# A change to a kernel

A Trainium2 kernel in raw Bass. Each change is traced through the code before it is run; then its result is given, and at the end why.

## The inputs

From the reference program:

~~~python
D_MODEL = 1024
BATCH = 1
SEQ = 512
DEPTH = 1
DEC_BATCH = 8
DEC_SEQ = 1
PAST_LEN = 4096
PAGE_SIZE = 128
HEAD_DIM = 64
N_HEADS_TOTAL = D_MODEL // HEAD_DIM
N_ATT_HEADS = N_HEADS_TOTAL // 2
N_RWKV_HEADS = N_HEADS_TOTAL - N_ATT_HEADS
ATT_WIDTH = N_ATT_HEADS * HEAD_DIM
RWKV_WIDTH = N_RWKV_HEADS * HEAD_DIM
DIL_PATTERNS = ((128, 1), (512, 4), (2048, 16))
MAX_WIN = max(w for w, _ in DIL_PATTERNS)
Q_BLOCK = 128
DECAY_LORA = max(32, int(round(1.8 * D_MODEL ** 0.5 / 32.0)) * 32)
AAA_LORA = max(32, int(round(1.8 * D_MODEL ** 0.5 / 32.0)) * 32)
GATE_LORA = max(32, int(round(0.6 * D_MODEL ** 0.8 / 32.0)) * 32)
D_FF = 256 * int(round(8 * D_MODEL / 3 / 256))
CONV_W = 3
LN_EPS = 1e-5
GN_EPS = 64e-5
ALPHA = (2.0 * DEPTH) ** 0.25
BETA = (8.0 * DEPTH) ** -0.25
RW_SPLITS = (RWKV_WIDTH, 2 * RWKV_WIDTH, 3 * RWKV_WIDTH, 3 * RWKV_WIDTH + DECAY_LORA, 3 * RWKV_WIDTH + DECAY_LORA + AAA_LORA)
IN_COLS = 3 * ATT_WIDTH + RW_COLS
~~~

The reference program's inputs, by name, type and shape:

~~~text
x_prompt: float32 [1, 512, 1024]
x_sample: float32 [8, 1, 1024]
cache_k_win: float32 [1, 8, 2048, 8, 64]
cache_v_win: float32 [1, 8, 2048, 8, 64]
state_shift: float32 [1, 8, 1024]
state_wkv: float32 [1, 8, 8, 64, 64]
state_conv: float32 [1, 8, 2, 2816]
w_in: float32 [1, 1024, 3360]
mu_shift: float32 [1, 1824]
w0: float32 [1, 512]
w_lora_up: float32 [1, 64, 512]
a0: float32 [1, 512]
a_lora_up: float32 [1, 64, 512]
g_lora_up: float32 [1, 160, 512]
k_k: float32 [1, 512]
k_a: float32 [1, 512]
r_k: float32 [1, 8, 64]
gn_w: float32 [1, 512]
gn_b: float32 [1, 512]
w_out: float32 [1, 1024, 1024]
ln1_g: float32 [1, 1024]
ln1_b: float32 [1, 1024]
w_ffn_in: float32 [1, 1024, 5632]
conv_w: float32 [1, 3, 2816]
conv_b: float32 [1, 2816]
w_ffn_out: float32 [1, 2816, 1024]
ln2_g: float32 [1, 1024]
ln2_b: float32 [1, 1024]
~~~

## The kernel

This version passes the check below. Parts that the changes do not touch are left out, as marked.

~~~python
import math
from contextlib import ExitStack
import numpy as np
import concourse.bass as bass
from concourse import mybir
F32 = mybir.dt.float32
F32R = mybir.dt.float32r
ALU = mybir.AluOpType
ACT = mybir.ActivationFunctionType
AX = mybir.AxisListType.X
P = 128
D = 1024
T = 512
B = 8
HD = 64
H = 8
AW = H * HD
# ... lines 18 to 22 left out
TB = T // P
CC = AW // P
XC = T + 2 * B
XH = XC // 2
# ... lines 27 to 31 left out
DEC = math.exp(-0.5)
# ... lines 33 to 37 left out
J_KK, J_R, J_K, J_V = (3 + i * CC for i in range(4))
# ... lines 39 to 42 left out
S_DOWN = S_FF + 2 * FT
N_SLOTS = S_DOWN + 3 * KT
NPAR = N_RW + 7 * CC + 4 * KT + 4 * FT + 2 + 4
# ... lines 46 to 52 stand in the diff
C_KK = C_A0 + CC
C_KA = C_KK + CC
C_RK = C_KA + CC
# ... lines 56 to 63 left out
C_EPS = C_CB + FT
C_QUAD = C_EPS + 2
def slot_plan():
    plan = [(s, 0, KT, True, True) for s in range(S_DOWN)]
    for m in range(KT):
        for i, (a, b) in enumerate(DOWN):
            plan.append((S_DOWN + m, a, b - a, i == 0, i == len(DOWN) - 1))
    return plan
def shape_constants():
    i = np.arange(P)
    c = {}
    c["ident"] = np.eye(P, dtype=np.float32)
# ... lines 76 to 88 stand in the diff
    c["dist"] = dist.astype(np.float32)
    c["lcount"] = np.where(n > 0, np.log(np.maximum(n, 1)), NEG).astype(np.float32)
    far = np.full((NSB, P), -1)
# ... lines 92 to 97 left out
    sb = np.where(far >= 0, np.log(np.maximum(m, 1)) - slope[:, None, None] * far, NEG)
# ... lines 99 to 103 left out
def layer(nc, a):
# ... lines 105 to 107 left out
    def sem(name):
        return perm.enter_context(nc.semaphore(name))
    def sb(stack, name, shape, dt=F32):
        return stack.enter_context(nc.sbuf_tensor(name, shape, dt))
    banks = perm.enter_context(nc.psum_tensor("banks", [P, 8, 512], F32))
# ... lines 113 to 115 left out
    ident = sb(perm, "ident", [P, P])
# ... lines 117 to 119 left out
    mixa_lo = sb(perm, "mixa_lo", [P, CC, TC], F32R)
    def col(k):
        return par[:, k:k + 1]
# ... lines 123 to 130 stand in the diff
    pa = ExitStack()
    x_hi = sb(pa, "x_hi", [P, KT, XC], F32R)
# ... lines 133 to 135 left out
    dist = sb(pa, "dist", [P, T])
    lcount = sb(pa, "lcount", [P, T])
# ... lines 138 to 144 left out
    kv = sb(pa, "kv", [P, NKV, NSB * AW])
    srow = sb(pa, "srow", [B, 3 * AW])
    qs = sb(pa, "qs", [P, AW])
    sscore = sb(pa, "sscore", [P, NSB, B * H])
    sprob = sb(pa, "sprob", [P, NSB, B * H])
    ssoft = qs[0:B * H, 0:NSB * P]
    sbias = sb(pa, "sbias", [B * H, NSB * P])
# ... lines 152 to 163 stand in the diff
    ssa = sb(pb, "ssa", [P, 2, 32])
    gath = sb(pb, "gath", [P, CC, 6, B])
    sixr = sb(pb, "sixr", [6 * B, AW])
    yrow = sb(pb, "yrow", [B, AW])
    swk = w_raw[:, :, :].rearrange("p a n -> p (a n)").rearrange("p (v k) -> p v k", k=HD)
# ... lines 169 to 186 stand in the diff
    mixb_lo = sb(pb3, "mixb_lo", [P, CC, TC], F32R)
    sq = sb(pb3, "sq", [P, 2, XC])
# ... lines 189 to 191 left out
    pb.close()
    mixer.close()
# ... lines 194 to 257 left out
    outs = sem("outs")
# ... lines 259 to 269 left out
    ends_in = sem("ends_in")
    ends_done = sem("ends_done")
# ... lines 272 to 289 left out
    edec_done = sem("edec_done")
    qb_done = sem("qb_done")
    vt_ps = sem("vt_ps")
    vt_done = sem("vt_done")
    bt_ps = sem("bt_ps")
    bt_done = sem("bt_done")
    sc_ps = sem("sc_ps")
    sc_done = sem("sc_done")
    xt_done = sem("xt_done")
    x0_ps = sem("x0_ps")
    x0_done = sem("x0_done")
    p_ps = sem("p_ps")
# ... lines 302 to 316 stand in the diff
    gn_v = sem("gn_v")
    gn_r = sem("gn_r")
# ... lines 319 to 353 left out
        def own(signal):
            count[signal.name] = count.get(signal.name, 0) + 1
            engine.wait_ge(signal, count[signal.name])
# ... lines 357 to 361 left out
    def _(sp):
        def weights(s):
            _, _, n, _, _ = plan[s]
# ... lines 365 to 368 left out
        def cache(i):
            src, off = (a["ck"], AW) if i < B else (a["cv"], 2 * AW)
# ... lines 371 to 379 left out
            rows = src[b].rearrange("r h d -> r (h d)")
            sp.dma_start(kv[:, r, 0:AW], rows[PAST - P:PAST, :]).then_inc(kv_landed[r], 16)
            sp.dma_start(kv[0:96, r, AW:2 * AW], rows[PAST - 512:PAST - 128:4, :]).then_inc(kv_landed[r], 16)
            sp.dma_start(kv[0:96, r, 2 * AW:3 * AW], rows[0:PAST - 512:16, :]).then_inc(kv_landed[r], 16)
            sp.dma_start(kv[96:97, r, AW:2 * AW], srow[b:b + 1, off:off + AW]).then_inc(kv_landed[r], 16)
        weights(0)
        weights(1)
        for n, t in (("ident", ident), ("par", par), ("head_sum", head_sum), ("head_mean", head_mean),
# ... lines 388 to 390 left out
            sp.dma_start(t[:], a[n]).then_inc(const_landed, 16)
        sp.dma_start(a["shift_out"], a["x_last"]).then_inc(outs, 16)
        for s in range(2, N_IN):
            weights(s)
            if s == FIRST_TICK + 2:
                for i in range(NKV):
                    cache(i)
                sp.dma_start(a["att_out"], att[:, CC:3 * CC, :]).then_inc(outs, 16)
            if s >= FIRST_TICK + 5:
                cache(s - FIRST_TICK - 5 + NKV)
        sp.wait_ge(a_pv, UNITS)
        sp.dma_start(pt[:, 0, :], a["own_head"]).then_inc(s_own_landed, 16)
        for i in range(N_IN - FIRST_TICK - 5 + NKV, 2 * B):
            cache(i)
        sp.wait_ge(w_hi_ready, N_IN)
        sp.wait_ge(w_lo_ready, N_IN)
        for v in range(2):
            sp.dma_start(swk[64 * v:64 * v + 64], a["swkv"][:, 32 * v:32 * v + 32, :]).then_inc(wkv_landed, 16)
        sp.wait_ge(ga_row, 1)
        for v in range(2):
            for q in range(6):
                if q == 3:
                    continue
                sp.dma_start(svec[64 * v:64 * v + 64, q, :],
                             sixr[q * B:q * B + B, :].rearrange("b (h k) -> b h k", k=HD)).then_inc(sv_landed, 16)
            sp.dma_start(sval[64 * v:64 * v + 64, :],
                         sixr[3 * B:4 * B, :].rearrange("b (h k) -> b h k", k=HD)[:, :, 32 * v:32 * v + 32])\
                .then_inc(sv_landed, 16)
        sp.wait_ge(sw_a, 6)
        for v in range(2):
            sp.dma_start(a["swkv_out"][:, 32 * v:32 * v + 32, :], swk[64 * v:64 * v + 64]).then_inc(state_left, 16)
        sp.wait_ge(sw_y, 1)
# ... lines 423 to 430 stand in the diff
        sp.wait_ge(gn_lo, CC)
        sp.wait_ge(outs, 48)
        sp.dma_start(z[:, :, :], a["xc"]).then_inc(z_landed, 16)
        sp.dma_start(cstate[:, :, :], a["cstate"]).then_inc(z_landed, 16)
        for s in range(N_IN + 2, N_SLOTS):
            weights(s)
        sp.wait_ge(tail_done, FT)
        sp.dma_start(a["conv_out"], tail[:, :, :]).then_inc(outs, 16)
        for m in range(KT):
            sp.wait_ge(ln_o, KT + m + 1)
            sp.dma_start(a["y_out"][:, m, :], z[:, m, :]).then_inc(outs, 16)
        sp.wait_ge(outs, 16 * (4 + KT))
    @block.gpsimd
    def _(pool):
        own = settled(pool)
        def w_low(s):
            n = plan[s][2]
            pool.wait_ge(w_hi_ready, s + 1)
            pool.tensor_tensor(w_lo[:, s % 2, 0:n * P], w_raw[:, s % 2, 0:n * P],
                               w_hi[:, s % 2, 0:n * P].bitcast(F32), ALU.subtract).then_inc(w_lo_ready, 1)
# ... lines 451 to 457 left out
        def products(b):
# ... lines 459 to 461 left out
            rows = kv[:, r, :].rearrange("p (t n) -> p t n", t=NSB)
# ... lines 463 to 498 left out
    def _(ac):
        own = settled(ac)
# ... lines 501 to 583 left out
        ac.activation(ssoft[:, :], ssoft[:, :], ACT.Exp, bias=sstat[:, 0:1], accum_out=sstat[:, 1:2]).then_inc(s_exp, 1)
        own(s_exp)
        ac.wait_ge(rw_ready, N_RW)
        ac.activation(rw[0:64, J_WA, :], rw[0:64, J_WA, :], ACT.Tanh).then_inc(lo_act, 1)
        own(lo_act)
        ac.activation(rw[:, J_G:J_G + 2, :], rw[:, J_G:J_G + 2, :], ACT.Sigmoid).then_inc(lo_act, 1)
        own(lo_act)
        ac.wait_ge(slot_used, N_IN)
        ac.wait_ge(outs, 32)
        for c in range(CC):
            for i, (dst, bias) in enumerate(((yy, C_W0), (aa, C_A0))):
                g = 2 * c + i
                ac.wait_ge(lora_ps, g + 1)
                ac.activation(dst[:, c, :].rearrange("p (a b) -> p a b", a=2), bank2(g)[:, :, 0:XH], ACT.Sigmoid,
                              bias=col(bias + c)).then_inc(lora_out, 1)
                own(lora_out)
        for tb in range(TB):
            ac.wait_ge(vt_ps, tb + 1)
            ac.activation(vt[:, tb, :], banks[:, 6, :], ACT.Copy).then_inc(vt_done, 1)
# ... lines 603 to 607 left out
        for c in range(CC):
# ... lines 609 to 611 left out
            ac.activation(tmp[:, 0, :], rw[:, J_KK + c, :], ACT.Square).then_inc(kk_sq, 1)
            own(kk_sq)
            ac.wait_ge(kk_cl, c + 1)
            ac.activation(tmp[:, 1, :], tmp[:, 1, :], ACT.Sqrt).then_inc(kk_rt, 1)
            own(kk_rt)
# ... lines 617 to 625 stand in the diff
        ac.wait_ge(s_sum, 1)
# ... lines 627 to 686 stand in the diff
                ac.wait_ge(gn_v, c - 1)
            ac.activation(sq[:, c % 2, :], yy[:, c, :], ACT.Square).then_inc(gn_q, 1)
            own(gn_q)
        def gn_root(c):
            ac.wait_ge(gn_v, c + 1)
            ac.activation(sd[:, c % 2, :].rearrange("p (a b) -> p a b", a=2), banks[:, 6:8, 0:XH], ACT.Sqrt,
                          bias=col(C_EPS + 1)).then_inc(gn_r, 1)
            own(gn_r)
        def gn_high(c):
            ac.wait_ge(gn_o, c + 1)
            ac.activation(mixb_hi[:, c, 0:T], yy[:, c, 0:T], ACT.Copy).then_inc(gn_hi, 1)
            own(gn_hi)
            ac.activation(mixb_hi[:, c, T:TC], yy[:, c, T + 1:XC:2], ACT.Copy).then_inc(gn_hi, 1)
# ... lines 700 to 713 left out
        def norm_act(k):
# ... lines 715 to 722 left out
            ac.activation(lsd[:, :].rearrange("p (a b) -> p a b", a=2), banks[:, 6:8, 0:TH], ACT.Sqrt,
                          bias=col(C_EPS)).then_inc(ln_r, 1)
            own(ln_r)
            if k == 0:
                for c in range(KT):
                    ac.wait_ge(ln_o, c + 1)
                    ac.activation(x1_hi[:, c, :], z[:, c, :], ACT.Copy).then_inc(ln_hi, 1)
# ... lines 730 to 756 left out
    def _(ve):
        own = settled(ve)
        chain = [0]
        def link(ins):
            chain[0] += 1
            ins.then_inc(dve, 1)
            ve.wait_ge(dve, chain[0])
        def tt(out, a0, a1, op):
            return ve.tensor_tensor(out, a0, a1, op)
        def stt(out, a0, s, a1, op0, op1):
            return ve.scalar_tensor_tensor(out, a0, s, a1, op0, op1)
# ... lines 768 to 794 left out
        def norm(q):
# ... lines 796 to 799 left out
            tt(onrm[:, :].rearrange("p (h d) -> p h d", d=HD), banks[:, 6, :].rearrange("p (h d) -> p h d", d=HD),
               rinv[:, q * H:(q + 1) * H].unsqueeze(2).broadcast_to([P, H, HD]), ALU.mult).then_inc(a_norm, 1)
            own(a_norm)
        def mix_lo(q):
            ve.wait_ge(a_mix_hi, q + 1)
            tt(mixa_lo[:, :, q * P:q * P + P], banks[:, 6, :].rearrange("p (c t) -> p c t", c=CC),
               mixa_hi[:, :, q * P:q * P + P].bitcast(F32), ALU.subtract).then_inc(a_mix_lo, 1)
# ... lines 807 to 835 left out
        def own_heads(g):
            ve.wait_ge(s_own_landed, 16)
            ve.wait_ge(s_pv, 4 * g + 4)
            tt(sw[:, g, :], banks[:, 7, :], pt[:, 0, :], ALU.mult).then_inc(s_own, 1)
            own(s_own)
        ve.wait_ge(slot_used, N_IN)
        ve.wait_ge(outs, 32)
        ve.tensor_copy(gath[:, :, 3, :], rw[:, J_V:J_V + CC, T + 1:XC:2]).then_inc(ga_done, 1)
# ... lines 844 to 849 stand in the diff
            ve.tensor_scalar(kk, k, col(C_KK + c), None, ALU.mult).then_inc(kk_in, 1)
            own(kk_in)
# ... lines 852 to 854 left out
            link(ve.tensor_scalar(tmp[:, 2, :], aa[:, c, :], col(C_KA + c), onemka[:, c:c + 1], ALU.mult, ALU.add))
            link(tt(k, k, tmp[:, 2, :], ALU.mult))
            stt(tmp[:, 2, :], r, col(C_RK + c), k, ALU.mult, ALU.mult).then_inc(bo_in, 1)
            own(bo_in)
            ve.wait_ge(kk_ps, c + 1)
# ... lines 860 to 868 stand in the diff
            tt(aa[:, c, :], kk, aa[:, c, :], ALU.mult).then_inc(kk_done, 1)
            own(kk_done)
            ve.wait_ge(bo_ps, c + 1)
            ve.wait_ge(vt_done, TB)
            tt(v.rearrange("p (a b) -> p a b", a=2), banks[:, 2 * (c % 2):2 * (c % 2) + 2, 0:XH],
# ... lines 874 to 876 left out
                own_heads(c // 2)
        for q, src in ((0, rw[:, J_R:J_R + CC]), (1, yy), (2, rw[:, J_K:J_K + CC]), (4, rw[:, J_KK:J_KK + CC]),
# ... lines 879 to 972 stand in the diff
                    own(sw_sa)
                if n == 2 and l == 1:
# ... lines 975 to 988 stand in the diff
            tt(y2, y2, banks[:, 4:6, 0:XH], ALU.subtract).then_inc(gn_c, 1)
            own(gn_c)
        def gn_scale(c):
            ve.wait_ge(gn_r, c + 1)
            link(ve.reciprocal(rsd[:, :], sd[:, c % 2, :]))
            link(tt(yy[:, c, :], yy[:, c, :], rsd[:, :], ALU.mult))
            link(stt(yy[:, c, :], yy[:, c, :], col(C_GW + c), rw[:, J_V + c, :], ALU.mult, ALU.add))
            ve.wait_ge(gate_ps, c + 1)
            y2 = yy[:, c, :].rearrange("p (a b) -> p a b", a=2)
            tt(y2, y2, bank2(c)[:, :, 0:XH], ALU.mult).then_inc(gn_o, 1)
# ... lines 999 to 1014 left out
        def residual(k, o, c):
            ve.wait_ge(slot_used, done(o))
            z2 = z[:, c, :].rearrange("p (a b) -> p a b", a=2)
            stt(z2, z2, ALPHA, bank2(o)[:, :, 0:TH], ALU.mult, ALU.add).then_inc(z_ready, 1)
            own(z_ready)
        def norm_dve(k):
            ve.wait_ge(ln_m, k + 1)
            for c in range(KT):
                z2 = z[:, c, :].rearrange("p (a b) -> p a b", a=2)
                tt(z2, z2, banks[:, 4:6, 0:TH], ALU.subtract).then_inc(ln_c, 1)
# ... lines 1025 to 1073 left out
    def _(pe):
        def product(s, hi, lo, width, free, beside=None):
            o, k0, n, first, last = plan[s]
# ... lines 1077 to 1090 left out
        def mm(out, l, r, start=True, stop=True):
            return pe.matmul(out, l, r, start=start, stop=stop)
# ... lines 1093 to 1108 left out
        def scores(u):
            q, h = divmod(u, H)
            lo, n = 64 * (h % 2), (q + 1) * P
# ... lines 1112 to 1222 left out
        for c in range(CC):
            ins = pe.transpose(banks[0:6 * B, 6, c * P:(c + 1) * P], gath[:, c, :, :].rearrange("p q b -> p (q b)"),
                               ident[:, :])
        ins.then_inc(ga_ps, 1)
        pe.wait_ge(s_own, 2)
        for g in range(2):
            for c in range(CC):
                ins = mm(banks[:, 7, c * B + 4 * g:c * B + 4 * g + 4], sw[:, g, c * P:(c + 1) * P],
                         par[:, C_QUAD:C_QUAD + 4])
# ... lines 1232 to 1258 stand in the diff
                    pe.wait_ge(x0_done, 2 * n + g + 1)
                else:
# ... lines 1261 to 1337 stand in the diff
        pe.wait_ge(d_done, 2 * (NLEV - 1) * TB)
# ... lines 1339 to 1350 stand in the diff
            for half in range(2):
                ins = mm(banks[:, 4 + half, 0:XH], head_mean[:, :], yy[:, c, half * XH:(half + 1) * XH])
# ... lines 1353 to 1360 left out
        def gate(c):
            if c >= 2:
                pe.wait_ge(gn_o, c - 1)
            for half in range(2):
                o, hs = bank2(c)[:, half, 0:XH], slice(half * XH, (half + 1) * XH)
# ... lines 1366 to 1438 left out
def kernel(**inputs):
# ... lines 1440 to 1456 left out
    rows = [mu_tiles] + [w[n].reshape(-1, P) for n in
# ... lines 1458 to 1490 left out
    new = slice(T + 1, XC, 2)
# ... lines 1492 to 1498 left out
~~~

## The check

Each version is built for the chip and then run in the instruction-level simulator with its race detector on. The run must end, and the outputs must be finite and agree with the reference within bounds. A version can fail by a data race, a semaphore race, a deadlock, NaN or inf, wrong values, a read of memory that it has not written, or a refusal by the build. The simulator fills memory that was never written with NaN and refuses most reads of bytes that still belong to an earlier tile.

## Change 1, to the kernel above

~~~diff
--- before.py
+++ after.py
@@ -46,7 +46,9 @@
 NSB = 3
 NKV = 3
 UNITS = TB * H
-NLEV = 7
+CH = 64
+NCH = T // CH
+NLEV = 6
 C_MU = 0
 C_W0 = C_MU + N_RW
 C_A0 = C_W0 + CC
@@ -76,13 +78,16 @@
     c["head_sum"] = (i[:, None] // HD == i[None, :] // HD).astype(np.float32)
     c["head_mean"] = c["head_sum"] / HD
     c["all_mean"] = np.full((P, P), 1.0 / D, np.float32)
-    lev = np.zeros((P, NLEV, P), np.float32)
+    k, t = i % CH, np.arange(CH)
+    lev = np.zeros((P, NLEV + 1, CH), np.float32)
     for l in range(NLEV):
-        t, s = i[:, None] >> l, i[None, :] >> l
-        lev[:, l] = (t % 2 == 1) & (s == t - 1)
-    lev[:, 0] = lev[:, 0].T.copy()
+        row, at = k[:, None] >> l, t[None, :] >> l
+        if l == 0:
+            row, at = at, row
+        lev[:, l] = (row % 2 == 1) & (at == row - 1)
+    lev[:, NLEV] = k[:, None] == t[None, :]
     c["level"] = lev
-    before, upto = i[:, None] < i[None, :], i[:, None] <= i[None, :]
+    before, upto = k[:, None] < t[None, :], k[:, None] <= t[None, :]
     c["causal"] = np.concatenate([before, upto, before, upto], 1).astype(np.float32)
     dist = (T - P) + i[:, None] - np.arange(T)[None, :]
     n = (dist >= 0) * ((dist <= 128) * 1 + (dist % 4 == 0) * 1 + (dist % 16 == 0) * 1)
@@ -123,8 +128,8 @@
     mixer = ExitStack()
     head_sum = sb(mixer, "head_sum", [P, P])
     head_mean = sb(mixer, "head_mean", [P, P])
-    level = sb(mixer, "level", [P, NLEV, P])
-    causal = sb(mixer, "causal", [P, 4 * P])
+    level = sb(mixer, "level", [P, NLEV + 1, CH])
+    causal = sb(mixer, "causal", [P, 4 * CH])
     rw = sb(mixer, "rw", [P, N_RW + CC, XC])
     low_up = sb(mixer, "low_up", [P, AW])
     gate_up = sb(mixer, "gate_up", [P, 2, AW])
@@ -152,12 +157,12 @@
     sstat = sb(pa, "sstat", [B * H, 4])
     pa.close()
     pb = ExitStack()
-    cum = sb(pb, "cum", [P, CC, TB, P + 1])
+    cum = sb(pb, "cum", [P, CC, NCH, CH + 1])
     aa = sb(pb, "aa", [P, CC, XC])
     yy = sb(pb, "yy", [P, CC, XC])
     vt = sb(pb, "vt", [P, TB, AW])
-    refs = sb(pb, "refs", [P, 2, CC * TB])
-    ends = sb(pb, "ends", [P, 2, CC * TB])
+    refs = sb(pb, "refs", [P, CC, NCH])
+    dec = sb(pb, "dec", [P, CC, NCH])
     swt = sb(pb, "swt", [P, 32, HD])
     svec = sb(pb, "svec", [P, 6, HD])
     sval = sb(pb, "sval", [P, 32])
@@ -169,18 +174,22 @@
     pb1 = ExitStack()
     tmp = sb(pb1, "tmp", [P, 3, XC])
     onemka = sb(pb1, "onemka", [P, CC])
-    ones = sb(pb1, "ones", [P, P])
+    ones = sb(pb1, "ones", [P, NCH * (CH + 1)])
     pb1.close()
     pb2 = ExitStack()
-    edec = sb(pb2, "edec", [P, 2, CC, P + 1])
-    ms = sb(pb2, "ms", [P, 2, H, 4 * P])
-    xx = sb(pb2, "xx", [P, H, 2, P])
-    xf = sb(pb2, "xf", [P, H, P])
-    pm = sb(pb2, "pm", [P, H, P])
-    btok = sb(pb2, "btok", [P, 2, AW])
-    nr = sb(pb2, "nr", [P, 2, AW // 2])
-    uu = sb(pb2, "uu", [P, AW])
-    st = sb(pb2, "st", [P, 2, CC * HD])
+    edec = sb(pb2, "edec", [P, 2, 2, NCH, CH + 1])
+    ms = sb(pb2, "ms", [P, 2, H, 4 * CH])
+    xx = sb(pb2, "xx", [P, H, 2, CH])
+    xf = sb(pb2, "xf", [P, H, CH])
+    pm = sb(pb2, "pm", [P, H, CH])
+    rhs2 = sb(pb2, "rhs2", [P, H, 2 * HD])
+    atok = sb(pb2, "atok", [P, AW])
+    ktok = sb(pb2, "ktok", [P, AW])
+    nwu = sb(pb2, "nwu", [P, H, 2 * HD])
+    mt = sb(pb2, "mt", [P, 2, CC * HD])
+    nv = sb(pb2, "nv", [P, 2, CC * HD])
+    snew = sb(pb2, "snew", [P, CC * HD])
+    st = sb(pb2, "st", [P, NCH + 1, CC * HD])
     pb2.close()
     pb3 = ExitStack()
     mixb_hi = sb(pb3, "mixb_hi", [P, CC, TC], F32R)
@@ -302,15 +311,19 @@
     p_done = sem("p_done")
     d_ps = sem("d_ps")
     d_done = sem("d_done")
-    r_ps = sem("r_ps")
-    r_done = sem("r_done")
-    u_ps = sem("u_ps")
-    u_done = sem("u_done")
-    y_ps = sem("y_ps")
-    y_done = sem("y_done")
-    st_ps = sem("st_ps")
+    b1_ps = sem("b1_ps")
+    b1_done = sem("b1_done")
+    wu_ps = sem("wu_ps")
+    wu_done = sem("wu_done")
+    mr_ps = sem("mr_ps")
+    mr_done = sem("mr_done")
+    ny_ps = sem("ny_ps")
+    nv_done = sem("nv_done")
+    y0_done = sem("y0_done")
+    ch_ps = sem("ch_ps")
     st_done = sem("st_done")
-    st_zero = sem("st_zero")
+    yi_ps = sem("yi_ps")
+    yi_done = sem("yi_done")
     gn_m = sem("gn_m")
     gn_c = sem("gn_c")
     gn_q = sem("gn_q")
@@ -423,8 +436,8 @@
         for v in range(2):
             sp.dma_start(yrow[:, :].rearrange("b (h k) -> b h k", k=HD)[:, :, 32 * v:32 * v + 32],
                          ssa[64 * v:64 * v + 64, 1, :]).then_inc(y_landed, 16)
-        sp.wait_ge(st_done, TB)
-        sp.dma_start(a["wkv_out"], st[:, 0, :]).then_inc(outs, 16)
+        sp.wait_ge(st_done, NCH)
+        sp.dma_start(a["wkv_out"], st[:, NCH, :]).then_inc(outs, 16)
         sp.wait_ge(state_left, 32)
         for s in range(N_IN, N_IN + 2):
             weights(s)
@@ -617,9 +630,15 @@
         ac.wait_ge(ga_done, 6)
         ac.activation(gath[:, :, 1, :], gath[:, :, 1, :], ACT.Exp, scale=-DEC).then_inc(ga_exp, 1)
         own(ga_exp)
-        ac.wait_ge(ends_in, 4)
-        ac.activation(ends[:, :, :], ends[:, :, :], ACT.Exp).then_inc(ends_done, 1)
-        own(ends_done)
+        def decays(c):
+            ac.wait_ge(ends_in, c + 1)
+            if c >= 2:
+                ac.wait_ge(qb_done, 4 * (c - 1))
+            for i, sign in enumerate((-DEC, DEC)):
+                ac.activation(edec[:, c % 2, i, :, :], cum[:, c, :, :], ACT.Exp, scale=sign).then_inc(edec_done, 1)
+                own(edec_done)
+        decays(0)
+        decays(1)
         ac.wait_ge(ga_ps, 1)
         ac.activation(sixr[:, :], banks[0:6 * B, 6, :], ACT.Copy).then_inc(ga_row, 1)
         own(ga_row)
@@ -627,60 +646,69 @@
         ac.activation(mixa_hi[:, :, T:TC], banks[:, 7, 0:CC * B].rearrange("p (c b) -> p c b", c=CC), ACT.Copy)\
             .then_inc(s_mix_hi, 1)
         own(s_mix_hi)
-        def decays(n):
-            if n >= 1:
-                ac.wait_ge(qb_done, 4 * n)
-            for c in range(CC):
-                k = c * TB + n
-                for i, sign in enumerate((-DEC, DEC)):
-                    ac.activation(edec[:, i, c, :], cum[:, c, n, :], ACT.Exp, scale=sign, bias=refs[:, i, k:k + 1])\
-                        .then_inc(edec_done, 1)
-                    own(edec_done)
         def x0_copy(n):
             for g in range(2):
                 ac.wait_ge(x0_ps, 2 * n + g + 1)
-                ac.activation(xx[:, 4 * g:4 * g + 4, 0, :], banks[:, 4 + g, :].rearrange("p (h s) -> p h s", h=4),
-                              ACT.Copy).then_inc(x0_done, 1)
+                ac.activation(xx[:, 4 * g:4 * g + 4, 0, :],
+                              banks[:, 4 + g, 0:256].rearrange("p (h s) -> p h s", h=4), ACT.Copy).then_inc(x0_done, 1)
                 own(x0_done)
-        def r_copy(n):
-            ac.wait_ge(r_ps, n + 1)
-            ac.activation(nr[:, :, :], banks[:, 6:8, 0:AW // 2], ACT.Copy, scale=-1.0).then_inc(r_done, 1)
-            own(r_done)
-        def u_copy(n):
-            ac.wait_ge(u_ps, n + 1)
-            ac.activation(uu[:, :], banks[:, 6, :], ACT.Copy).then_inc(u_done, 1)
-            own(u_done)
-        def y_copy(n):
-            ac.wait_ge(y_ps, n + 1)
-            ac.activation(yy[:, :, n * P:n * P + P], banks[:, 7, :].rearrange("p (c t) -> p c t", c=CC), ACT.Copy)\
-                .then_inc(y_done, 1)
-            own(y_done)
+        def b1_copy(n):
+            ac.wait_ge(b1_ps, n + 1)
+            ac.activation(rhs2[:, :, HD:2 * HD], banks[:, 2, :].rearrange("p (h v) -> p h v", h=H), ACT.Copy)\
+                .then_inc(b1_done, 1)
+            own(b1_done)
+        def wu_copy(n):
+            for g in range(2):
+                ac.wait_ge(wu_ps, 2 * n + g + 1)
+                ac.activation(nwu[:, 4 * g:4 * g + 4, :], banks[:, 2 + g, :].rearrange("p (h v) -> p h v", h=4),
+                              ACT.Copy, scale=-1.0).then_inc(wu_done, 1)
+                own(wu_done)
+        def ny_copy(n):
+            ac.wait_ge(ny_ps, n + 1)
+            for j in range(2):
+                ac.activation(nv[:, j, :], banks[:, 2 + j, 0:256], ACT.Copy).then_inc(nv_done, 1)
+                own(nv_done)
+            for j in range(2):
+                q = 2 * n + j
+                ac.activation(yy[:, :, q * CH:(q + 1) * CH],
+                              banks[:, 2 + j, 256:512].rearrange("p (c t) -> p c t", c=CC), ACT.Copy)\
+                    .then_inc(y0_done, 1)
+                own(y0_done)
+        def token_copy(n):
+            for i in range(3):
+                ac.wait_ge(bt_ps, 3 * n + i + 1)
+                src = banks[:, 6 + i % 2, :]
+                if i < 2:
+                    ac.activation((atok if i == 0 else ktok)[:, :], src, ACT.Copy).then_inc(bt_done, 1)
+                else:
+                    ac.activation(rhs2[:, :, 0:HD], src.rearrange("p (h k) -> p h k", h=H), ACT.Copy)\
+                        .then_inc(bt_done, 1)
+                own(bt_done)
+        decays(2)
+        decays(3)
+        ac.wait_ge(ends_in, CC + 1)
+        ac.activation(dec[:, :, :], dec[:, :, :], ACT.Exp, scale=DEC).then_inc(ends_done, 1)
+        own(ends_done)
         ac.wait_ge(s_mix_lo, 1)
-        decays(0)
         x0_copy(0)
         for c in range(CC):
             ac.activation(rw[:, J_V + c, :], rw[:, J_V + c, :], ACT.Identity, bias=col(C_GB + c)).then_inc(vb_done, 1)
             own(vb_done)
         for n in range(TB):
             if n >= 1:
-                r_copy(n - 1)
-            if n + 1 < TB:
-                decays(n + 1)
-            if n >= 1:
-                u_copy(n - 1)
-                y_copy(n - 1)
-            for i in range(2):
-                ac.wait_ge(bt_ps, 2 * n + i + 1)
-                ac.activation(btok[:, i, :], banks[:, 6 + i, :], ACT.Copy).then_inc(bt_done, 1)
-                own(bt_done)
+                b1_copy(n - 1)
+                wu_copy(n - 1)
+                ny_copy(n - 1)
+            token_copy(n)
             if n + 1 < TB:
                 x0_copy(n + 1)
         ac.wait_ge(y_rows_ps, 1)
         ac.activation(yy[:, :, T + 1:XC:2], banks[:, 4, 0:CC * B].rearrange("p (c b) -> p c b", c=CC), ACT.Copy)\
             .then_inc(y_dec, 1)
         own(y_dec)
-        for f in (r_copy, u_copy, y_copy):
-            f(TB - 1)
+        b1_copy(TB - 1)
+        wu_copy(TB - 1)
+        ny_copy(TB - 1)
         def gn_square(c):
             ac.wait_ge(gn_c, c + 1)
             if c >= 2:
@@ -844,6 +872,7 @@
         own(ga_done)
         link(ve.tensor_scalar(onemka[:, :], par[:, C_KA:C_KA + CC], -1.0, 1.0, ALU.mult, ALU.add))
         link(ve.memset(ones[:, :], 1.0))
+        link(ve.memset(ones[:, 0:NCH * (CH + 1):CH + 1], 0.0))
         link(ve.memset(cum[:, :, :, 0:1], 0.0))
         for c in range(CC):
             r, k, v, kk = (rw[:, j + c, :] for j in (J_R, J_K, J_V, J_KK))
@@ -860,9 +889,9 @@
             ve.tensor_scalar(tmp[:, 1, :].rearrange("p (a b) -> p a b", a=2), banks[:, 4:6, 0:XH], 1e-24, None,
                              ALU.max).then_inc(kk_cl, 1)
             own(kk_cl)
-            for n in range(TB):
-                link(ve.tensor_tensor_scan(cum[:, c, n, 1:P + 1], ones[:, :], yy[:, c, n * P:n * P + P], 0.0,
-                                           ALU.mult, ALU.add))
+            link(ve.tensor_copy(cum[:, c, :, 1:CH + 1], yy[:, c, 0:T].rearrange("p (n t) -> p n t", t=CH)))
+            x = cum[:, c, :, :].rearrange("p n t -> p (n t)")
+            link(ve.tensor_tensor_scan(x, ones[:, :], x, 0.0, ALU.mult, ALU.add))
             ve.wait_ge(kk_rt, c + 1)
             link(ve.reciprocal(tmp[:, 1, :], tmp[:, 1, :]))
             link(tt(kk, kk, tmp[:, 1, :], ALU.mult))
@@ -879,94 +908,97 @@
                        (5, aa)):
             ve.tensor_copy(gath[:, :, q, :], src[:, :, T + 1:XC:2]).then_inc(ga_done, 1)
             own(ga_done)
-        mid = cum[:, :, :, 64]
-        for i, sign in enumerate((DEC, -DEC)):
-            ve.tensor_scalar(refs[:, i, :].rearrange("p (c n) -> p c n", c=CC), mid, sign, None, ALU.mult)\
-                .then_inc(ends_in, 1)
+        link(ve.tensor_copy(refs[:, :, :], cum[:, :, :, CH // 2]))
+        for c in range(CC):
+            x = cum[:, c, :, :]
+            tt(x, x, refs[:, c, :].unsqueeze(2).broadcast_to([P, NCH, CH + 1]), ALU.subtract).then_inc(ends_in, 1)
             own(ends_in)
-        ve.tensor_copy(ends[:, 0, :], refs[:, 1, :]).then_inc(ends_in, 1)
-        own(ends_in)
-        stt(ends[:, 1, :].rearrange("p (c n) -> p c n", c=CC), cum[:, :, :, P], -DEC,
-            refs[:, 0, :].rearrange("p (c n) -> p c n", c=CC), ALU.mult, ALU.add).then_inc(ends_in, 1)
+        link(tt(dec[:, :, 0:NCH - 1], cum[:, :, 1:NCH, 0], cum[:, :, 0:NCH - 1, CH], ALU.subtract))
+        ve.tensor_scalar(dec[:, :, NCH - 1:NCH], cum[:, :, NCH - 1:NCH, CH], -1.0, None, ALU.mult).then_inc(ends_in, 1)
         own(ends_in)
         ve.wait_ge(s_mix_hi, 1)
         tt(mixa_lo[:, :, T:TC], banks[:, 7, 0:CC * B].rearrange("p (c b) -> p c b", c=CC),
            mixa_hi[:, :, T:TC].bitcast(F32), ALU.subtract).then_inc(s_mix_lo, 1)
         own(s_mix_lo)
-        def transform(n):
-            tok = slice(n * P, n * P + P)
-            ve.wait_ge(edec_done, 8 * (n + 1))
-            for x, e in ((rw[:, J_KK:J_KK + CC, tok], edec[:, 0, :, 0:P]),
-                         (rw[:, J_R:J_R + CC, tok], edec[:, 0, :, 1:P + 1]),
-                         (aa[:, :, tok], edec[:, 1, :, 1:P + 1]),
-                         (rw[:, J_K:J_K + CC, tok], edec[:, 1, :, 1:P + 1])):
+        def transform(c):
+            ve.wait_ge(edec_done, 2 * (c + 1))
+            for j, x, e in ((J_KK, rw, edec[:, c % 2, 0, :, 0:CH]), (J_R, rw, edec[:, c % 2, 0, :, 1:CH + 1]),
+                            (0, aa, edec[:, c % 2, 1, :, 1:CH + 1]), (J_K, rw, edec[:, c % 2, 1, :, 1:CH + 1])):
+                x = x[:, j + c, 0:T].rearrange("p (n t) -> p n t", t=CH)
                 tt(x, x, e, ALU.mult).then_inc(qb_done, 1)
                 own(qb_done)
+        eye = level[:, NLEV, :]
         def masked(n):
-            for h in range(H):
-                ve.wait_ge(sc_ps, H * n + h + 1)
-                tt(ms[:, n % 2, h, :], banks[:, h % 4, :], causal[:, :], ALU.mult).then_inc(sc_done, 1)
-                own(sc_done)
             for g in range(2):
+                ve.wait_ge(sc_ps, 2 * n + g + 1)
+                for p in range(2):
+                    tt(ms[:, n % 2, 4 * g + p:4 * g + 4:2, :],
+                       banks[:, 2 * g + p, :].rearrange("p (c s) -> p c s", c=2),
+                       causal[:, :].unsqueeze(1).broadcast_to([P, 2, 4 * CH]), ALU.mult).then_inc(sc_done, 1)
+                    own(sc_done)
                 hs = slice(4 * g, 4 * g + 4)
-                link(tt(pm[:, hs, :], ms[:, n % 2, hs, 0:P], level[:, 0, :].unsqueeze(1).broadcast_to([P, 4, P]),
+                link(tt(pm[:, hs, :], ms[:, n % 2, hs, 0:CH], level[:, 0, :].unsqueeze(1).broadcast_to([P, 4, CH]),
                         ALU.mult))
-                tt(xx[:, hs, 1, :], ident[:, :].unsqueeze(1).broadcast_to([P, 4, P]), pm[:, hs, :], ALU.subtract)\
+                tt(xx[:, hs, 1, :], eye.unsqueeze(1).broadcast_to([P, 4, CH]), pm[:, hs, :], ALU.subtract)\
                     .then_inc(xt_done, 1)
                 own(xt_done)
-        def by_tile(x):
-            return x.rearrange("p (c v) -> p c v", c=CC)
-        def per_tile(i, n):
-            return ends[:, i, n::TB].unsqueeze(2).broadcast_to([P, CC, HD])
-        def state_in(n):
-            tt(by_tile(st[:, 1, :]), by_tile(st[:, 0, :]), per_tile(0, n), ALU.mult).then_inc(st_zero, 1)
-            own(st_zero)
-        def state_out(n):
-            ve.wait_ge(st_ps, n + 1)
-            link(tt(st[:, 1, :], st[:, 1, :], banks[:, 6, 0:CC * HD], ALU.add))
-            tt(by_tile(st[:, 0, :]), by_tile(st[:, 1, :]), per_tile(1, n), ALU.mult).then_inc(st_done, 1)
-            own(st_done)
-        def halves(h0, n, l):
+        def halves(n, l):
             for g in range(2):
                 k = (NLEV - 1) * 2 * n + 2 * (l - 1) + g
                 hs = slice(4 * g, 4 * g + 4)
                 ve.wait_ge(p_ps, k + 1)
-                if l < NLEV - 1:
-                    tt(pm[:, hs, :], banks[:, 4 + g, :].rearrange("p (h s) -> p h s", h=4),
-                       level[:, l, :].unsqueeze(1).broadcast_to([P, 4, P]), ALU.mult).then_inc(p_done, 1)
-                    own(p_done)
-                else:
-                    ve.tensor_copy(pm[64:P, hs, 0:64], banks[64:P, 4 + g, 0:256].rearrange("p (h s) -> p h s", h=4))\
-                        .then_inc(p_done, 1)
-                    own(p_done)
+                tt(pm[:, hs, :], banks[:, 4 + g, 0:256].rearrange("p (h s) -> p h s", h=4),
+                   level[:, l, :].unsqueeze(1).broadcast_to([P, 4, CH]), ALU.mult).then_inc(p_done, 1)
+                own(p_done)
+        def updates(n, l):
             for g in range(2):
                 k = (NLEV - 1) * 2 * n + 2 * (l - 1) + g
                 hs = slice(4 * g, 4 * g + 4)
                 ve.wait_ge(d_ps, k + 1)
-                d = banks[:, 2 * g:2 * g + 2, :].rearrange("p a (i j s) -> p (a i) j s", i=2, j=2)
-                if l < NLEV - 2:
-                    tt(xx[:, hs, :, :].rearrange("p h a s -> p (h a s)"),
-                       xx[:, hs, :, :].rearrange("p h a s -> p (h a s)"),
-                       banks[:, 2 * g:2 * g + 2, :].rearrange("p a b -> p (a b)"), ALU.subtract).then_inc(d_done, 1)
-                    own(d_done)
-                elif l == NLEV - 2:
-                    link(tt(xx[:, hs, 0, :], xx[:, hs, 0, :], d[:, :, 0, :], ALU.subtract))
-                    tt(xf[:, hs, :], xx[:, hs, 1, :], d[:, :, 1, :], ALU.subtract).then_inc(d_done, 1)
-                    own(d_done)
+                if l < NLEV - 1:
+                    x = xx[:, hs, :, :].rearrange("p h a s -> p (h a s)")
+                    tt(x, x, banks[:, g, :], ALU.subtract).then_inc(d_done, 1)
                 else:
-                    ve.tensor_scalar(xf[0:64, hs, 64:P], banks[0:64, 2 * g, 0:256].rearrange("p (h s) -> p h s", h=4),
-                                     -1.0, None, ALU.mult).then_inc(d_done, 1)
-                    own(d_done)
-        ve.wait_ge(ends_done, 1)
-        link(ve.memset(st[:, 0, :], 0.0))
+                    tt(xf[:, hs, :], xx[:, hs, 1, :], banks[:, g, 0:256].rearrange("p (h s) -> p h s", h=4),
+                       ALU.subtract).then_inc(d_done, 1)
+                own(d_done)
+        def transitions(n):
+            ve.wait_ge(mr_ps, n + 1)
+            for j in range(2):
+                q = 2 * n + j
+                tt(mt[:, j, :].rearrange("p (c k) -> p c k", c=CC),
+                   banks[:, 6 + j, 0:256].rearrange("p (c k) -> p c k", c=CC),
+                   eye.unsqueeze(1).broadcast_to([P, CC, CH]), ALU.add).then_inc(mr_done, 1)
+                own(mr_done)
+                r = rw[:, J_R:J_R + CC, q * CH:(q + 1) * CH]
+                tt(r, r, banks[:, 6 + j, 256:512].rearrange("p (c t) -> p c t", c=CC), ALU.add).then_inc(mr_done, 1)
+                own(mr_done)
+        def chain_state(q):
+            ve.wait_ge(nv_done, q + 1)
+            new = nv[:, q % 2, :]
+            if q >= 1:
+                ve.wait_ge(ch_ps, q)
+                link(tt(snew[:, :], nv[:, q % 2, :], banks[:, 2, 0:256], ALU.add))
+                new = snew[:, :]
+            tt(st[:, q + 1, :].rearrange("p (c v) -> p c v", c=CC), new.rearrange("p (c v) -> p c v", c=CC),
+               dec[:, :, q].unsqueeze(2).broadcast_to([P, CC, HD]), ALU.mult).then_inc(st_done, 1)
+            own(st_done)
+        def add_y(n):
+            ve.wait_ge(yi_ps, n + 1)
+            ve.wait_ge(y0_done, 2 * n + 2)
+            skip = CH if n == 0 else 0
+            y = yy[:, :, n * P + skip:n * P + P]
+            tt(y, y, banks[:, 3, :].rearrange("p (c t) -> p c t", c=CC)[:, :, skip:P], ALU.add).then_inc(yi_done, 1)
+            own(yi_done)
         ve.memset(yy[:, :, T:XC:2], 0.0).then_inc(y_pad, 1)
         own(y_pad)
-        transform(0)
+        for c in range(CC):
+            transform(c)
+        ve.wait_ge(ends_done, 1)
         masked(0)
-        state_in(0)
         for n in range(TB):
             for l in range(1, NLEV):
-                halves(0, n, l)
+                halves(n, l)
                 if n == 0 and l == 1:
                     ve.wait_ge(sw_a, 1)
                     ve.tensor_reduce(ssa[:, 0, :], swt[:, :, :], AX, ALU.add).then_inc(sw_sa, 1)
@@ -975,14 +1007,20 @@
                     ve.wait_ge(sw_a, 7)
                     ve.tensor_reduce(ssa[:, 1, :], swt[:, :, :], AX, ALU.add).then_inc(sw_y, 1)
                     own(sw_y)
-                if l == 3 and n + 1 < TB:
-                    transform(n + 1)
-                if l == 4 and n >= 1:
-                    state_out(n - 1)
-                    state_in(n)
+                if l == 5 and n >= 1:
+                    chain_state(2 * n - 2)
+                updates(n, l)
+                if l == 3 and n >= 1:
+                    transitions(n - 1)
+            if n >= 1:
+                chain_state(2 * n - 1)
+                add_y(n - 1)
             if n + 1 < TB:
                 masked(n + 1)
-        state_out(TB - 1)
+        transitions(TB - 1)
+        chain_state(NCH - 2)
+        chain_state(NCH - 1)
+        add_y(TB - 1)
         def gn_center(c):
             ve.wait_ge(gn_m, c + 1)
             y2 = yy[:, c, :].rearrange("p (a b) -> p a b", a=2)
@@ -1232,27 +1270,34 @@
         ins.then_inc(s_sum, 1)
         def head(h):
             return 64 * (h % 2), h // 2, slice(h * HD, (h + 1) * HD)
+        def rows(j):
+            return slice(CH * j, CH * j + CH)
         def chunk_scores(n):
-            pe.wait_ge(qb_done, 4 * n + 4)
+            pe.wait_ge(qb_done, 4 * CC)
             pe.wait_ge(bo_done, CC)
             if n >= 1:
                 pe.wait_ge(d_done, 2 * (NLEV - 1) * n)
-            tok = slice(n * P, n * P + P)
-            for h in range(H):
-                lo, c, _ = head(h)
-                if h >= 4:
-                    pe.wait_ge(sc_done, H * n + h - 3)
-                for i, w in enumerate((aa[lo:lo + 64, c, tok], rw[lo:lo + 64, J_K + c, tok])):
-                    ins = mm(banks[:, h % 4, 2 * P * i:2 * P * (i + 1)].rearrange("p (a t) -> p a t", a=2), w,
-                             rw[lo:lo + 64, J_KK + c:J_R + c + 1:CC, tok])
+            for g in range(2):
+                if g == 1 and n >= 2:
+                    pe.wait_ge(st_done, 2 * n - 2)
+                    pe.wait_ge(yi_done, n - 1)
+                for c in (2 * g, 2 * g + 1):
+                    for i, x in enumerate((aa[:, c, :], rw[:, J_K + c, :])):
+                        for j in range(2):
+                            tok = slice((2 * n + j) * CH, (2 * n + j + 1) * CH)
+                            for p in range(2):
+                                o = banks[rows(j), 2 * g + p, 256 * (c % 2) + 2 * CH * i:256 * (c % 2) + 2 * CH * (i + 1)]
+                                ins = mm(o.rearrange("p (a t) -> p a t", a=2), x[rows(p), tok],
+                                         rw[rows(p), J_KK + c:J_R + c + 1:CC, tok])
                 ins.then_inc(sc_ps, 1)
             for g in range(2):
                 pe.wait_ge(xt_done, 2 * n + g + 1)
                 for i in range(4):
-                    ins = pe.transpose(banks[:, 4 + g, i * P:(i + 1) * P], xx[:, 4 * g + i, 1, :], ident[:, :])
+                    for j in range(2):
+                        ins = mm(banks[rows(j), 4 + g, i * CH:(i + 1) * CH], xx[rows(j), 4 * g + i, 1, :],
+                                 level[rows(j), NLEV, :])
                 ins.then_inc(x0_ps, 1)
-        def one_level(n, l):
-            last = l == NLEV - 1
+        def half_products(n, l):
             for g in range(2):
                 k = (NLEV - 1) * 2 * n + 2 * (l - 1) + g
                 if l == 1:
@@ -1261,77 +1306,106 @@
                     pe.wait_ge(d_done, k - 1)
                 for i in range(4):
                     h = 4 * g + i
-                    if last:
-                        ins = mm(banks[64:P, 4 + g, i * 64:(i + 1) * 64], ms[0:64, n % 2, h, 64:P], xx[0:64, h, 0, 0:64])
-                    else:
-                        ins = mm(banks[:, 4 + g, i * P:(i + 1) * P], ms[:, n % 2, h, 0:P], xx[:, h, 0, :])
+                    for j in range(2):
+                        ins = mm(banks[rows(j), 4 + g, i * CH:(i + 1) * CH], ms[rows(j), n % 2, h, 0:CH],
+                                 xx[rows(j), h, 0, :])
                 ins.then_inc(p_ps, 1)
+        def full_products(n, l):
             for g in range(2):
                 k = (NLEV - 1) * 2 * n + 2 * (l - 1) + g
                 pe.wait_ge(p_done, k + 1)
                 for i in range(4):
                     h = 4 * g + i
-                    if last:
-                        ins = mm(banks[0:64, 2 * g, i * 64:(i + 1) * 64], pm[64:P, h, 0:64], xf[64:P, h, 64:P])
-                    else:
-                        o = banks[:, 2 * g + i // 2, 256 * (i % 2):256 * (i % 2) + 256]
-                        mm(o[:, 0:P], xx[:, h, 1, :], pm[:, h, :])
-                        ins = mm(o[:, P:2 * P], pm[:, h, :], xx[:, h, 1, :])
+                    for j in range(2):
+                        if l == NLEV - 1:
+                            ins = mm(banks[rows(j), g, i * CH:(i + 1) * CH], pm[rows(j), h, :], xx[rows(j), h, 1, :])
+                        else:
+                            o = banks[rows(j), g, 2 * i * CH:2 * (i + 1) * CH]
+                            mm(o[:, 0:CH], xx[rows(j), h, 1, :], pm[rows(j), h, :])
+                            ins = mm(o[:, CH:2 * CH], pm[rows(j), h, :], xx[rows(j), h, 1, :])
                 ins.then_inc(d_ps, 1)
-        def right_side(n):
-            pe.wait_ge(st_zero, n + 1)
-            pe.wait_ge(bt_done, 2 * n + 2)
-            tok = slice(n * P, n * P + P)
+        def value_side(n):
+            pe.wait_ge(sc_done, 4 * n + 4)
             for h in range(H):
-                lo, c, hc = head(h)
-                o = banks[:, 6 + h % 2, c * HD:(c + 1) * HD]
-                mm(o, rw[lo:lo + 64, J_KK + c, tok], st[lo:lo + 64, 1, c * HD:(c + 1) * HD], True, False)
-                ins = mm(o, ms[:, n % 2, h, 2 * P:3 * P], vt[:, n, hc], False, True)
-            ins.then_inc(r_ps, 1)
-        def solve(n):
-            pe.wait_ge(r_done, n + 1)
+                for j in range(2):
+                    ins = mm(banks[rows(j), 2, h * HD:(h + 1) * HD], ms[rows(j), n % 2, h, 2 * CH:3 * CH],
+                             vt[rows(j), n, h * HD:(h + 1) * HD])
+            ins.then_inc(b1_ps, 1)
+        def solved(n):
+            pe.wait_ge(b1_done, n + 1)
+            pe.wait_ge(bt_done, 3 * n + 3)
             pe.wait_ge(d_done, 2 * (NLEV - 1) * (n + 1))
-            for h in range(H):
-                ins = mm(banks[:, 6, h * HD:(h + 1) * HD], xf[:, h, :], nr[:, h % 2, h // 2 * HD:(h // 2 + 1) * HD])
-            ins.then_inc(u_ps, 1)
-        def outputs(n):
-            pe.wait_ge(u_done, n + 1)
-            tok = slice(n * P, n * P + P)
-            for h in range(H):
-                lo, c, hc = head(h)
-                o = banks[lo:lo + 64, 7, c * P:(c + 1) * P]
-                mm(o, st[lo:lo + 64, 1, c * HD:(c + 1) * HD], rw[lo:lo + 64, J_R + c, tok], True, False)
-                mm(o, uu[:, hc], ms[:, n % 2, h, P:2 * P], False, False)
-                ins = mm(o, vt[:, n, hc], ms[:, n % 2, h, 3 * P:4 * P], False, True)
-            ins.then_inc(y_ps, 1)
-        def state(n):
-            pe.wait_ge(u_done, n + 1)
-            for h in range(H):
-                lo, c, hc = head(h)
-                o = banks[lo:lo + 64, 6, c * HD:(c + 1) * HD]
-                mm(o, btok[:, 0, hc], uu[:, hc], True, False)
-                ins = mm(o, btok[:, 1, hc], vt[:, n, hc], False, True)
-            ins.then_inc(st_ps, 1)
+            for g in range(2):
+                for i in range(4):
+                    for j in range(2):
+                        ins = mm(banks[rows(j), 2 + g, i * P:(i + 1) * P], xf[rows(j), 4 * g + i, :],
+                                 rhs2[rows(j), 4 * g + i, :])
+                ins.then_inc(wu_ps, 1)
+        def heads_by_chunk():
+            return [(c, j, p, 2 * c + p) for c in range(CC) for j in range(2) for p in range(2)]
+        def step_terms(n):
+            pe.wait_ge(wu_done, 2 * n + 2)
+            for c, j, p, h in heads_by_chunk():
+                w = nwu[rows(j), h, 0:HD]
+                mm(banks[rows(p), 6 + j, c * HD:(c + 1) * HD], w, atok[rows(j), h * HD:(h + 1) * HD])
+                ins = mm(banks[rows(p), 6 + j, 256 + c * CH:256 + (c + 1) * CH], w, ms[rows(j), n % 2, h, CH:2 * CH])
+            ins.then_inc(mr_ps, 1)
+        def value_terms(n):
+            for c, j, p, h in heads_by_chunk():
+                u, v = nwu[rows(j), h, HD:2 * HD], vt[rows(j), n, h * HD:(h + 1) * HD]
+                o = banks[rows(p), 2 + j, c * HD:(c + 1) * HD]
+                mm(o, atok[rows(j), h * HD:(h + 1) * HD], u, True, False)
+                mm(o, ktok[rows(j), h * HD:(h + 1) * HD], v, False, True)
+                o = banks[rows(p), 2 + j, 256 + c * CH:256 + (c + 1) * CH]
+                mm(o, u, ms[rows(j), n % 2, h, CH:2 * CH], True, False)
+                ins = mm(o, v, ms[rows(j), n % 2, h, 3 * CH:4 * CH], False, True)
+            ins.then_inc(ny_ps, 1)
+        def chain_step(q):
+            pe.wait_ge(st_done, q)
+            pe.wait_ge(mr_done, 2 * q + 1)
+            pe.wait_ge(y0_done, q + 2 - q % 2)
+            for c in range(CC):
+                for p in range(2):
+                    ins = mm(banks[rows(p), 2, c * HD:(c + 1) * HD], mt[rows(p), q % 2, c * HD:(c + 1) * HD],
+                             st[rows(p), q, c * HD:(c + 1) * HD])
+            ins.then_inc(ch_ps, 1)
+        def state_outputs(n):
+            pe.wait_ge(mr_done, 4 * n + 4)
+            pe.wait_ge(st_done, 2 * n + 1)
+            for j in range(2):
+                q = 2 * n + j
+                if q == 0:
+                    continue
+                for c in range(CC):
+                    for p in range(2):
+                        ins = mm(banks[rows(p), 3, c * P + j * CH:c * P + (j + 1) * CH], st[rows(p), q, c * HD:(c + 1) * HD],
+                                 rw[rows(p), J_R + c, q * CH:(q + 1) * CH])
+            ins.then_inc(yi_ps, 1)
         def to_tokens(n):
-            if n >= 1:
-                pe.wait_ge(y_done, n)
-                pe.wait_ge(st_done, n)
-            else:
+            if n == 0:
                 pe.wait_ge(ga_row, 1)
                 pe.wait_ge(s_mix_lo, 1)
-            for i in range(2):
+            else:
+                pe.wait_ge(mr_done, 4 * n)
+            for i, x in enumerate((aa[:, 0:CC, :], rw[:, J_K:J_K + CC, :], rw[:, J_KK:J_KK + CC, :])):
+                if i == 2:
+                    pe.wait_ge(bt_done, 3 * n + 1)
                 for c in range(CC):
-                    x = aa[:, c, n * P:n * P + P] if i == 0 else rw[:, J_K + c, n * P:n * P + P]
-                    ins = pe.transpose(banks[:, 6 + i, c * P:(c + 1) * P], x, ident[:, :])
+                    ins = pe.transpose(banks[:, 6 + i % 2, c * P:(c + 1) * P], x[:, c, n * P:n * P + P], ident[:, :])
                 ins.then_inc(bt_ps, 1)
         chunk_scores(0)
         for n in range(TB):
             for l in range(1, NLEV):
-                one_level(n, l)
+                half_products(n, l)
                 if n >= 1 and l <= 4:
-                    (right_side, solve, outputs, state)[l - 1](n - 1)
-                if l == 5:
-                    to_tokens(n)
+                    (value_side, solved, step_terms, value_terms)[l - 1](n - 1)
+                if n >= 2 and l == 5:
+                    chain_step(2 * n - 2)
+                full_products(n, l)
+            if n >= 1:
+                chain_step(2 * n - 1)
+                state_outputs(n - 1)
+            to_tokens(n)
             if n + 1 < TB:
                 chunk_scores(n + 1)
         pe.wait_ge(y_landed, 32)
@@ -1339,12 +1413,16 @@
         for c in range(CC):
             ins = pe.transpose(banks[:, 4, c * B:(c + 1) * B], yrow[:, c * P:(c + 1) * P], ident[0:B, 0:B])
         ins.then_inc(y_rows_ps, 1)
-        for f in (right_side, solve, outputs, state):
+        pe.wait_ge(st_done, NCH - 2)
+        pe.wait_ge(yi_done, TB - 1)
+        for f in (value_side, solved, step_terms, value_terms):
             f(TB - 1)
+        chain_step(NCH - 2)
+        chain_step(NCH - 1)
+        state_outputs(TB - 1)
         pe.wait_ge(y_pad, 1)
-        pe.wait_ge(y_done, TB)
+        pe.wait_ge(yi_done, TB)
         pe.wait_ge(y_dec, 1)
-        pe.wait_ge(st_done, TB)
         def gn_mean(c):
             if c >= 1:
                 pe.wait_ge(gn_c, c)
~~~

### Trace

1. Hunks, in the diff's order.
 - Constants: CH=64, NCH=8, NLEV=6. `level` becomes [P,7,64], with an identity in slot 6; `causal` becomes [P,256].
 - Buffers: `cum` [P,4,8,65]; `refs` and `dec` [P,4,8]; `ones` 520. The `pb2` set is rebuilt.
 - Semaphores: the r/u/y/st_zero set is replaced by b1, wu, mr, ny/nv/y0, ch, yi.
 - SP: `wkv_out` reads `st[:, NCH, :]` after `st_done` 8.
 - ACT: `decays(c)` per column tile, plus new copies out of banks 2, 3, 6, 7.
 - DVE: one segmented scan, `transform(c)`, `transitions`, `chain_state`, `add_y`.
 - PE: 64-row products; banks 0-3 scores, 4-5 halves, 0-1 updates, 2-3 value work, chain and outputs, 6-7 tokens and transitions.

2. Space, in words per partition. Old `pb2`: 1032+8192+2048+1024+1024+1024+512+512+512=15880. New: 2080+4096+1024+512+512+1024+512+512+1024+512+512+256+2304=14880. `cum` grows by 16, `level` shrinks by 448 and `causal` by 256. `pb1` is 1584+4+520=2108, below `pb2`. No growth in the total.

3. Does `edec` overwrite live `pb1` bytes? It covers `tmp` and part of `ones`. `decays(0)` waits `ends_in` 1, which DVE raises after all four scans and after its `kk_ps` and `bo_ps` waits for every c. The PE and DVE readers of `tmp` are therefore finished.

4. Scan. `ones` is 0 at 0,65,...,455 and `cum[...,0:1]` is 0, so each segment starts at 0*state+0. Source and destination are the same elements in one streamed order. Token 1 of segment 1 gives 1*0+yy[64], as wanted.

5. Decay algebra. `cum` becomes cum-mid, and `edec` takes exp of -DEC and +DEC times it, matching the old bias form. For q<7, `dec` = -mid(q+1)-(end(q)-mid(q)), scaled by DEC, which moves a state into the next chunk's reference. For q=7 it is -(end-mid), so `st[8]` is the plain final state. `ends_in` reaches 4+1=5, meeting `CC + 1`. DVE waits `ends_done` before it uses `dec`.

6. Start-up cycle? ACT does decays 0 and 1, then ga_row, s_mix_hi, then decays(2) waiting `qb_done` 4. DVE waits `s_mix_hi`, then transform(0) needs `edec_done` 2. That is already met, so qb_done 4 arrives; decays(3) waits 8, from transform(1). Both advance. PE's first scores wait for 16, after transform(3).

7. Scores. For c=2g+m, head 2c+p goes to bank 2g+p, columns 256m. DVE writes `ms` heads 4g+p and 4g+p+2 from those halves: shapes [P,2,256] on both sides. Moving operand `J_KK+c:J_R+c+1:CC` gives two blocks of 64, since J_R-J_KK=4. The row tile is p and the bank depends on p, so different row tiles do not meet in one bank.

8. Other row tiles. Half, update, b1, wu, x0, chain and yi products use row tile j to output rows j (or p to p). Two row tiles share a bank there, but in different quadrants. The Trainium skill's PSUM page gives the measured collision per bank × quadrant, though it also quotes the vendor's wording that different row tiles may not access one bank at the same time. The cross products (step_terms, value_terms) take row tile j into bank 2+j or 6+j, so each bank has one row tile. Each start/stop pair is adjacent, so no later start clears an open group.

9. Levels. For l=0 the mask is transposed, as before. x0 is `xx1` transposed through the identity slot. Level k: PE waits `d_done` k-1; for n=1, l=2, g=0, k=12, the count 11 is level 1 g=0. Updates: 4 heads × 2 × 64 = 512, one bank, matching `xx`. At l=5 `xf` = xx1 - pmᵀxx1 and is fully written. `solved(n-1)` at l=2 reads it before `updates(n,5)` rewrites it, because `d_ps` follows on PE.

10. Does `value_side(n-1)` overwrite scores n in bank 2? Its own wait, `sc_done` 4n, covers only the earlier mask. However `chunk_scores(n)` already waited `xt_done` 2n+2, raised by DVE after both reads of banks 2 and 3 for n. The suspicion is closed by that line.

11. Does `chunk_scores` overwrite chain or output data? For n=2, g=1 waits `st_done` 2 (chain_state(1) has read bank 2) and `yi_done` 1 (add_y(0) has read bank 3). For n=3 the values are 4 and 2. For n=1 no chain product exists yet, and `d_done` 10 follows masked(0). Banks 0-1 are covered by the same `d_done`.

12. Chain, q=0: DVE needs `nv_done` 1 and uses no PSUM, so `st[0]` is never read. q=1: PE needs `st_done` 1, `mr_done` 3, `y0_done` 2; DVE then needs `ch_ps` 1. q=2 (n=2, l=5): `st_done` 2, `mr_done` 5, `y0_done` 4; transitions(1) came at l=3, so 8 is reached. PE issues it before full_products 5, and DVE takes chain_state(2) before updates 5, so neither waits in a circle. q=7: `mr_done` 15, `y0_done` 8, supplied after the loop by transitions(3) and ny_copy(3).

13. Banks 2-3 later in a turn. b1_done precedes solved, `wu_done` 2n+2 precedes value_terms, and `y0_done` precedes chain_step. state_outputs(n-1) follows chain_step(2n-1) on PE and writes bank 3 only. It skips q=0; add_y(0) skips the same 64 columns, so stale bank contents are unread.

14. Banks 6-7. Token set n waits `mr_done` 4n; the third transpose waits `bt_done` 3n+1 before reusing bank 6. step_terms reuses both banks after solved waited `bt_done` 3n+3. At n=0, ga_row and s_mix_lo guard them.

15. Buffer reuse. `ms` slot n+1 replaces n-1 after `sc_ps`, which PE raises after value_terms(n-1). `atok`, `ktok`, `rhs2`, `nwu` are rewritten after the ny or wu signals of their last readers. `nv` is rewritten by ny_copy(3) only after `st_done` 6, waited by PE at the tail. `mt` is rewritten after chain_step of its slot, ahead of `mr_ps` on PE.

16. Algebra of the new form. u = nW·S + nU. nWᵀ·atok is the transposed M; adding the identity and using it as the stationary operand gives (I+M)S. r + nWᵀ·ms1 carries the state part of the output. `nv` and y0 carry the nU and v parts. The signs follow `scale=-1.0`. The exponent spans 32 tokens, at most about 19, so fp32 range holds.

17. Tail. The removed `st_done` and `y_done` waits are replaced by `yi_done` 4; add_y(3) is DVE's last act after chain_state(7), and it waited `y0_done` 8. `wkv_out` then brings `outs` to 48 before `z` lands. `st` starts at word 12576 of `pb2`; the printed `pb3` buffers lie far below, and lines 189-191 are left out.

18. No fault found. New operands are legal: one PSUM input per DVE instruction, fp32 writes, partition starts 0 or 64. The riskiest new access is the reuse of bank 2 by `value_side(n-1)` under a wait that names the wrong turn; `pe.wait_ge(xt_done, 2 * n + g + 1)` closes it. Remaining risk lies in diagonal row tiles sharing a bank and in unseen lines. The forecast is a pass.

Verdict before the run: it passes the check (chance of passing: 85 in 100).

### Result

The version passed the check. It also gave the right result on a Trainium2 chip.

## Why change 1 passed

A near version deadlocked:

~~~text
DeadlockException: Deadlock detected!
simulate(): machine quiescent with 11 timeline(s) still parked — deadlock:
  Core 0: ACT waits for DVE, DVE waits for ACT.
  Core 0: ACT is stuck at I-1491 (Activation, kernel.py:638): qb_done (Sem190) is 0 and must be >= 4. DVE I-3018 (TensorTensor, kernel.py:789) would add 1, but comes 3 instructions after I-3013, where DVE is stuck; 15 more instructions would add to it.
  Core 0: DVE is stuck at I-3013 (TensorTensor, kernel.py:789): s_mix_hi (Sem153) is 0 and must be >= 1. ACT I-1508 (Activation, kernel.py:647) would add 1, but comes 10 instructions after I-1491, where ACT is stuck.
[cut]
~~~

From that version to this one:

~~~diff
--- before.py
+++ after.py
@@ -631,5 +631,5 @@
         ac.activation(gath[:, :, 1, :], gath[:, :, 1, :], ACT.Exp, scale=-DEC).then_inc(ga_exp, 1)
         own(ga_exp)
-        for c in range(CC):
+        def decays(c):
             ac.wait_ge(ends_in, c + 1)
             if c >= 2:
@@ -638,7 +638,6 @@
                 ac.activation(edec[:, c % 2, i, :, :], cum[:, c, :, :], ACT.Exp, scale=sign).then_inc(edec_done, 1)
                 own(edec_done)
-        ac.wait_ge(ends_in, CC + 1)
-        ac.activation(dec[:, :, :], dec[:, :, :], ACT.Exp, scale=DEC).then_inc(ends_done, 1)
-        own(ends_done)
+        decays(0)
+        decays(1)
         ac.wait_ge(ga_ps, 1)
         ac.activation(sixr[:, :], banks[0:6 * B, 6, :], ACT.Copy).then_inc(ga_row, 1)
@@ -686,4 +685,9 @@
                         .then_inc(bt_done, 1)
                 own(bt_done)
+        decays(2)
+        decays(3)
+        ac.wait_ge(ends_in, CC + 1)
+        ac.activation(dec[:, :, :], dec[:, :, :], ACT.Exp, scale=DEC).then_inc(ends_done, 1)
+        own(ends_done)
         ac.wait_ge(s_mix_lo, 1)
         x0_copy(0)
~~~

The easiest break is the ACT start-up order. `edec` has two slots, so `decays(c)` must run `ac.wait_ge(qb_done, 4 * (c - 1))` from c = 2 on. DVE raises `qb_done` only in `transform`, after `ve.wait_ge(s_mix_hi, 1)`. ACT itself raises `s_mix_hi`.

The near version ran all four tiles in one loop ahead of the `sixr` and `mixa_hi` copies. Its message shows ACT stuck with `qb_done` 0, needing 4, while the `s_mix_hi` increment at I-1508 comes 10 instructions after I-1491. DVE is stuck at I-3013, three instructions before its first `qb_done` increment. The message names both sides of the cycle.

This version issues only `decays(0)` and `decays(1)` first, and neither waits on `qb_done`. ACT then raises `s_mix_hi`, and DVE finds `edec_done` 2 already there. `transform(0)` brings `qb_done` to 4 for `decays(2)`, and `transform(1)` brings it to 8 for `decays(3)`. The `dec` exponent follows. DVE asks for `ends_done` only after all four transforms, so that wait closes no circle.

The deciding rule comes from code and message: each engine reaches its waits in program order, and an increment placed behind a wait cannot satisfy it.

The trace in hindsight. Step 6 decided it: it asks about the start-up cycle and walks `s_mix_hi`, `edec_done` 2 and `qb_done` 4 and 8, the very chain that failed in the near version. Step 18 names bank 2 as the riskiest access instead, and step 10 closes that soundly with `xt_done` 2n+2.

The recounts agree: 14880 words, `d_done` 11 for k = 12, `mr_done` 15 and `y0_done` 8 for q = 7.

Step 17 rests in part on left-out lines for the `pb3` buffers. Step 8 left open whether row tiles may share a bank in different quadrants; the chip run gave the right result with these products, which fits the measured rule for that run.

To carry over. When a two-slot buffer adds a reuse wait to one engine's start-up sequence, check that the increments the other engine needs before it can free a slot are issued ahead of the first such wait.
